# Second MLP matmul phase: when the hidden-feature tiles are loaded and where the f accumulator tiles are declared, under the 41-slot 'ts' tag

A Trainium2 kernel in Tile, reviewed for correctness before it was run.

## The reference

~~~python
import math
import jax
import jax.numpy as jnp
from jax import lax
import numpy as np
D_MODEL = 1024
BATCH = 1
SEQ = 2048
DEPTH = 1
GRID_W = 64
CTX_LEN = 256
N_MIXERS = 4
D_FF = 4 * D_MODEL
N_MOD = 6
EPS = 1e-6
CONV_W = 3
HG_HEAD_DIM = 128
HG_HEADS = D_MODEL // HG_HEAD_DIM
HG_CHUNK = 32
S5_GROUP = 16
S5_GROUPS = D_MODEL // S5_GROUP
S5_STATE = 64
S5_DT_MIN = 1e-3
S5_DT_MAX = 1e-1
NA_HEADS = 16
NA_HEAD_DIM = D_MODEL // NA_HEADS
NA_ROWS = 8
NA_COLS = 16
NA_STRIP = 2 * NA_COLS
kernel_name = 'hybrid_interleaved_dit_block'
def _layers_of(mixer):
    return len(range(mixer, DEPTH, N_MIXERS))
def rmsnorm(x, g):
    xf = x.astype(jnp.float32)
    y = xf * lax.rsqrt(jnp.mean(xf * xf, axis=-1, keepdims=True) + EPS)
    return (y * g.astype(jnp.float32)).astype(x.dtype)
def modulate(h, shift, scale):
    return h * (1 + scale) + shift
def squared_relu_mlp(h, w_in, w_out):
    return jnp.square(jax.nn.relu(h @ w_in)) @ w_out
def depthwise_conv3(u, w):
    return lax.conv_general_dilated(u, w.astype(u.dtype)[:, None, :], window_strides=(1,),
                                    padding=((1, 1),), dimension_numbers=('NWC', 'WIO', 'NWC'),
                                    feature_group_count=u.shape[-1])
def short_gated_conv(h, w_in, conv_w, w_out):
    b_gate, c_gate, v = jnp.split(h @ w_in, 3, axis=-1)
    return (b_gate * depthwise_conv3(c_gate * v, conv_w)) @ w_out
def gla_chunked(q, k, v, log_f, s0):
    bsz, seq, nh, dk = q.shape
    dv = v.shape[-1]
    nc = seq // HG_CHUNK
    def chunks(t):
        return t.reshape(bsz, nc, HG_CHUNK, nh, t.shape[-1]).transpose(1, 0, 3, 2, 4)
    qc, kc, vc = chunks(q.astype(jnp.float32)), chunks(k.astype(jnp.float32)), chunks(v)
    b = jnp.cumsum(chunks(log_f.astype(jnp.float32)), axis=3)
    b_mid = b[:, :, :, HG_CHUNK // 2 - 1:HG_CHUNK // 2]
    b_last = b[:, :, :, -1:]
    scores = jnp.einsum('nbhtk,nbhsk->nbhts', qc * jnp.exp(b - b_mid), kc * jnp.exp(b_mid - b))
    prefix = jnp.tril(jnp.ones((HG_CHUNK, HG_CHUNK), dtype=bool))
    o_intra = jnp.einsum('nbhts,nbhsv->nbhtv', jnp.where(prefix, scores, 0.0), vc)
    q_out = qc * jnp.exp(b)
    k_state = kc * jnp.exp(b_last - b)
    decay_chunk = jnp.exp(b_last[:, :, :, 0, :])
    def step(s, xs):
        q_o, k_s, v_s, a = xs
        o = jnp.einsum('bhtk,bhkv->bhtv', q_o, s)
        s = a[..., None] * s + jnp.einsum('bhtk,bhtv->bhkv', k_s, v_s)
        return s, o
    s_fin, o_inter = lax.scan(step, s0, (q_out, k_state, vc, decay_chunk))
    o = (o_intra + o_inter).transpose(1, 0, 3, 2, 4).reshape(bsz, seq, nh, dv)
    return o, s_fin
def hgrn2_mixer(h_ctx, h_lat, w_in, lower_bound, g_norm, w_out, ctx_out):
    bsz = h_lat.shape[0]
    s0 = jnp.zeros((bsz, HG_HEADS, HG_HEAD_DIM, HG_HEAD_DIM), jnp.float32)
    def heads(t):
        return t.reshape(*t.shape[:2], HG_HEADS, HG_HEAD_DIM)
    def forget(t):
        f = lower_bound + (1 - lower_bound) * jax.nn.sigmoid(t.astype(jnp.float32))
        return heads(1 - f), heads(jnp.log(f))
    def project(h):
        q, inp, gate, f_fwd, f_bwd = jnp.split(h @ w_in, 5, axis=-1)
        return heads(q), heads(inp), gate, forget(f_fwd), forget(f_bwd)
    def flip(t):
        return t[:, ::-1]
    qc, vc, gc, (kcf, lcf), (kcb, lcb) = project(h_ctx)
    ql, vl, gl, (klf, llf), (klb, llb) = project(h_lat)
    oc_f, st_f = gla_chunked(qc, kcf, vc, lcf, s0)
    ol_f, _ = gla_chunked(ql, klf, vl, llf, st_f)
    oc_b, st_b = gla_chunked(flip(qc), flip(kcb), flip(vc), flip(lcb), s0)
    ol_b, _ = gla_chunked(flip(ql), flip(klb), flip(vl), flip(llb), st_b)
    def readout(o, gate):
        o = rmsnorm(o, g_norm.reshape(HG_HEADS, HG_HEAD_DIM))
        o = o.reshape(*o.shape[:2], D_MODEL).astype(gate.dtype)
        return (o * jax.nn.silu(gate)) @ w_out
    y_lat = readout(ol_f + flip(ol_b), gl)
    y_ctx = readout(oc_f + flip(oc_b), gc) if ctx_out else None
    return y_ctx, y_lat
def s5_discretise(lam_re, lam_im, log_dt, b_re, b_im):
    lam_re = jnp.minimum(lam_re.astype(jnp.float32), -1e-4)
    lam_im = lam_im.astype(jnp.float32)
    dt = jnp.exp(log_dt.astype(jnp.float32))[:, None]
    mag = jnp.exp(lam_re * dt)
    a_re, a_im = mag * jnp.cos(lam_im * dt), mag * jnp.sin(lam_im * dt)
    den = lam_re * lam_re + lam_im * lam_im
    f_re = ((a_re - 1) * lam_re + a_im * lam_im) / den
    f_im = (a_im * lam_re - (a_re - 1) * lam_im) / den
    b_re, b_im = b_re.astype(jnp.float32), b_im.astype(jnp.float32)
    bb_re = f_re[..., None] * b_re - f_im[..., None] * b_im
    bb_im = f_re[..., None] * b_im + f_im[..., None] * b_re
    return a_re, a_im, bb_re, bb_im
def s5_scan(bu_re, bu_im, a_re, a_im, init, reverse):
    if init is not None:
        i_re, i_im = init
        first = -1 if reverse else 0
        bu_re = bu_re.at[:, first].add(a_re * i_re - a_im * i_im)
        bu_im = bu_im.at[:, first].add(a_re * i_im + a_im * i_re)
    seq = bu_re.shape[1]
    a_seq_re = jnp.broadcast_to(a_re, (1, seq) + a_re.shape)
    a_seq_im = jnp.broadcast_to(a_im, (1, seq) + a_im.shape)
    def combine(e1, e2):
        a1r, a1i, b1r, b1i = e1
        a2r, a2i, b2r, b2i = e2
        return (a2r * a1r - a2i * a1i, a2r * a1i + a2i * a1r,
                a2r * b1r - a2i * b1i + b2r, a2r * b1i + a2i * b1r + b2i)
    _, _, x_re, x_im = lax.associative_scan(combine, (a_seq_re, a_seq_im, bu_re, bu_im),
                                            axis=1, reverse=reverse)
    return x_re, x_im
def s5_mixer(h_ctx, h_lat, lam_re, lam_im, log_dt, b_re, b_im, c_re, c_im, d_skip, w_glu, ctx_out):
    def grouped(h):
        return h.reshape(*h.shape[:2], S5_GROUPS, S5_GROUP).astype(jnp.float32)
    u_c, u_l = grouped(h_ctx), grouped(h_lat)
    d = d_skip.reshape(S5_GROUPS, S5_GROUP).astype(jnp.float32)
    y_c, y_l = d * u_c, d * u_l
    for direction in range(2):
        reverse = direction == 1
        a_re, a_im, bb_re, bb_im = s5_discretise(lam_re[direction], lam_im[direction],
                                                 log_dt[direction], b_re, b_im)
        cr, ci = c_re[direction].astype(jnp.float32), c_im[direction].astype(jnp.float32)
        def drive(u):
            return (jnp.einsum('bsgc,gnc->bsgn', u, bb_re), jnp.einsum('bsgc,gnc->bsgn', u, bb_im))
        def readout(xr, xi):
            return jnp.einsum('bsgn,gcn->bsgc', xr, cr) - jnp.einsum('bsgn,gcn->bsgc', xi, ci)
        xc_re, xc_im = s5_scan(*drive(u_c), a_re, a_im, None, reverse)
        end = 0 if reverse else -1
        xl_re, xl_im = s5_scan(*drive(u_l), a_re, a_im, (xc_re[:, end], xc_im[:, end]), reverse)
        y_l = y_l + readout(xl_re, xl_im)
        if ctx_out:
            y_c = y_c + readout(xc_re, xc_im)
    def glu(y):
        z = jax.nn.gelu(y.reshape(*y.shape[:2], D_MODEL)).astype(w_glu.dtype)
        val, gate = jnp.split(z @ w_glu, 2, axis=-1)
        return val * jax.nn.sigmoid(gate)
    return (glu(y_c) if ctx_out else None), glu(y_l)
def neighbourhood_attention(h_ctx, h_lat, w_qkv, rpb, w_out, ctx_out):
    bsz, seq, _ = h_lat.shape
    rows = seq // GRID_W
    kr = min(NA_ROWS, rows)
    n_cb = GRID_W // NA_COLS
    n_loc = kr * NA_STRIP
    scale = NA_HEAD_DIM ** -0.5
    def heads(t):
        return t.reshape(*t.shape[:2], NA_HEADS, NA_HEAD_DIM)
    q_l, k_l, v_l = (heads(t) for t in jnp.split(h_lat @ w_qkv, 3, axis=-1))
    k_c, v_c = (heads(t) for t in jnp.split(h_ctx @ w_qkv[:, D_MODEL:], 2, axis=-1))
    r = jnp.arange(rows)
    key_rows = jnp.clip(r - kr // 2, 0, rows - kr)[:, None] + jnp.arange(kr)
    qcol = (jnp.arange(n_cb) * NA_COLS)[:, None] + jnp.arange(NA_COLS)
    key_cols = (jnp.clip(jnp.arange(n_cb) * NA_COLS - NA_COLS // 2, 0, GRID_W - NA_STRIP)[:, None]
                + jnp.arange(NA_STRIP))
    q_start = jnp.clip(qcol - NA_COLS // 2, 0, GRID_W - NA_COLS)[..., None]
    kcol = key_cols[:, None, :]
    in_win = jnp.tile((kcol >= q_start) & (kcol < q_start + NA_COLS), (1, 1, kr))
    dr = key_rows - r[:, None] + (NA_ROWS - 1)
    dc = jnp.clip(kcol - qcol[..., None], 1 - NA_COLS, NA_COLS - 1) + (NA_COLS - 1)
    bias = rpb[:, dr[:, None, None, :, None], dc[None, :, :, None, :]]
    bias = bias.reshape(NA_HEADS, rows, n_cb, NA_COLS, n_loc).astype(jnp.float32)
    def gather(t):
        g = t.reshape(bsz, rows, GRID_W, NA_HEADS, NA_HEAD_DIM)
        g = g[:, key_rows[:, None, :, None], key_cols[None, :, None, :]]
        return g.reshape(bsz, rows, n_cb, n_loc, NA_HEADS, NA_HEAD_DIM)
    q_b = q_l.reshape(bsz, rows, n_cb, NA_COLS, NA_HEADS, NA_HEAD_DIM)
    k_win, v_win = gather(k_l), gather(v_l)
    s_loc = jnp.einsum('brjqhd,brjkhd->bhrjqk', q_b, k_win).astype(jnp.float32) * scale + bias
    s_loc = jnp.where(in_win, s_loc, -jnp.inf)
    s_ctx = jnp.einsum('brjqhd,bkhd->bhrjqk', q_b, k_c).astype(jnp.float32) * scale
    p = jax.nn.softmax(jnp.concatenate([s_loc, s_ctx], axis=-1), axis=-1).astype(v_l.dtype)
    o = (jnp.einsum('bhrjqk,brjkhd->brjqhd', p[..., :n_loc], v_win)
         + jnp.einsum('bhrjqk,bkhd->brjqhd', p[..., n_loc:], v_c))
    y_lat = o.reshape(bsz, seq, D_MODEL) @ w_out
    y_ctx = None
    if ctx_out:
        q_c = heads(h_ctx @ w_qkv[:, :D_MODEL])
        s_cc = jnp.einsum('bqhd,bkhd->bhqk', q_c, k_c).astype(jnp.float32) * scale
        p_cc = jax.nn.softmax(s_cc, axis=-1).astype(v_c.dtype)
        o_c = jnp.einsum('bhqk,bkhd->bqhd', p_cc, v_c)
        y_ctx = o_c.reshape(bsz, h_ctx.shape[1], D_MODEL) @ w_out
    return y_ctx, y_lat
def setup_inputs(seed: int = 0) -> dict:
    key = jax.random.key(seed)
    keys = iter(jax.random.split(key, 32))
    f32 = jnp.float32
    def normal(shape, std):
        return jax.random.normal(next(keys), shape, f32) * std
    n_a, n_b, n_c, n_d = (_layers_of(m) for m in range(N_MIXERS))
    d = D_MODEL
    lam_shape = (n_c, 2, S5_GROUPS, S5_STATE)
    return {
        'x': normal((BATCH, SEQ, d), 1.0),
        'c': normal((BATCH, d), 1.0),
        'ctx': normal((BATCH, CTX_LEN, d), 1.0),
        'c_ctx': normal((d,), 1.0),
        'ada_w': normal((DEPTH, d, N_MOD * d), 0.5 * d ** -0.5),
        'ada_b': normal((DEPTH, N_MOD * d), 0.02),
        'norm_gains': 1.0 + normal((DEPTH, 4, d), 0.02),
        'mlp_w_in': normal((DEPTH, d, D_FF), d ** -0.5),
        'mlp_w_out': normal((DEPTH, D_FF, d), D_FF ** -0.5),
        'sc_w_in': normal((n_a, d, 3 * d), d ** -0.5),
        'sc_conv': normal((n_a, CONV_W, d), CONV_W ** -0.5),
        'sc_w_out': normal((n_a, d, d), d ** -0.5),
        'hg_w_in': normal((n_b, d, 5 * d), d ** -0.5),
        'hg_lower_bound': normal((DEPTH, d), 0.1),
        'hg_norm': 1.0 + normal((n_b, d), 0.02),
        'hg_w_out': normal((n_b, d, d), d ** -0.5),
        's5_lam_re': -0.5 + normal(lam_shape, 0.01),
        's5_lam_im': math.pi * jnp.arange(S5_STATE, dtype=f32) + normal(lam_shape, 0.01),
        's5_log_dt': jax.random.uniform(next(keys), (n_c, 2, S5_GROUPS), f32,
                                        math.log(S5_DT_MIN), math.log(S5_DT_MAX)),
        's5_b_re': normal((n_c, S5_GROUPS, S5_STATE, S5_GROUP), (2 * S5_GROUP) ** -0.5),
        's5_b_im': normal((n_c, S5_GROUPS, S5_STATE, S5_GROUP), (2 * S5_GROUP) ** -0.5),
        's5_c_re': normal((n_c, 2, S5_GROUPS, S5_GROUP, S5_STATE), (2 * S5_STATE) ** -0.5),
        's5_c_im': normal((n_c, 2, S5_GROUPS, S5_GROUP, S5_STATE), (2 * S5_STATE) ** -0.5),
        's5_d': normal((n_c, d), 1.0),
        's5_w_glu': normal((n_c, d, 2 * d), d ** -0.5),
        'na_w_qkv': normal((n_d, d, 3 * d), d ** -0.5),
        'na_rpb': normal((n_d, NA_HEADS, 2 * NA_ROWS - 1, 2 * NA_COLS - 1), 0.1),
        'na_w_out': normal((n_d, d, d), d ** -0.5),
    }
def reference(x, c, ctx, c_ctx, ada_w, ada_b, norm_gains, mlp_w_in, mlp_w_out,
              sc_w_in, sc_conv, sc_w_out, hg_w_in, hg_lower_bound, hg_norm, hg_w_out,
              s5_lam_re, s5_lam_im, s5_log_dt, s5_b_re, s5_b_im, s5_c_re, s5_c_im, s5_d, s5_w_glu,
              na_w_qkv, na_rpb, na_w_out):
    lb_all = jnp.cumsum(jax.nn.softmax(hg_lower_bound.astype(jnp.float32), axis=0), axis=0)
    lb_all = lb_all - lb_all[0]
    h_lat, h_ctx = x, ctx
    for i in range(DEPTH):
        kind, j = i % N_MIXERS, i // N_MIXERS
        ctx_out = i < DEPTH - 1
        mod_lat = [m[:, None, :] for m in jnp.split(jax.nn.silu(c) @ ada_w[i] + ada_b[i], N_MOD, axis=-1)]
        mod_ctx = jnp.split(jax.nn.silu(c_ctx) @ ada_w[i] + ada_b[i], N_MOD, axis=-1)
        g_pre, g_post, g_pre_ff, g_post_ff = norm_gains[i]
        a_lat = modulate(rmsnorm(h_lat, g_pre), mod_lat[0], mod_lat[1])
        a_ctx = modulate(rmsnorm(h_ctx, g_pre), mod_ctx[0], mod_ctx[1]) if (ctx_out or kind != 0) else None
        if kind == 0:
            y_lat = short_gated_conv(a_lat, sc_w_in[j], sc_conv[j], sc_w_out[j])
            y_ctx = short_gated_conv(a_ctx, sc_w_in[j], sc_conv[j], sc_w_out[j]) if ctx_out else None
        elif kind == 1:
            y_ctx, y_lat = hgrn2_mixer(a_ctx, a_lat, hg_w_in[j], lb_all[i], hg_norm[j], hg_w_out[j], ctx_out)
        elif kind == 2:
            y_ctx, y_lat = s5_mixer(a_ctx, a_lat, s5_lam_re[j], s5_lam_im[j], s5_log_dt[j], s5_b_re[j],
                                    s5_b_im[j], s5_c_re[j], s5_c_im[j], s5_d[j], s5_w_glu[j], ctx_out)
        else:
            y_ctx, y_lat = neighbourhood_attention(a_ctx, a_lat, na_w_qkv[j], na_rpb[j], na_w_out[j], ctx_out)
        h_lat = h_lat + mod_lat[2] * rmsnorm(y_lat.astype(h_lat.dtype), g_post)
        if ctx_out:
            h_ctx = h_ctx + mod_ctx[2] * rmsnorm(y_ctx.astype(h_ctx.dtype), g_post)
        f_lat = squared_relu_mlp(modulate(rmsnorm(h_lat, g_pre_ff), mod_lat[3], mod_lat[4]), mlp_w_in[i], mlp_w_out[i])
        h_lat = h_lat + mod_lat[5] * rmsnorm(f_lat.astype(h_lat.dtype), g_post_ff)
        if ctx_out:
            f_ctx = squared_relu_mlp(modulate(rmsnorm(h_ctx, g_pre_ff), mod_ctx[3], mod_ctx[4]), mlp_w_in[i], mlp_w_out[i])
            h_ctx = h_ctx + mod_ctx[5] * rmsnorm(f_ctx.astype(h_ctx.dtype), g_post_ff)
    return h_lat
_drawn_inputs = setup_inputs
def setup_inputs(seed=0):
    import zlib
    import numpy as np
    out = dict(_drawn_inputs(seed))
    spreads = {}
    factors = {'norm_gains': 3.828}
    for name, (base, spread) in spreads.items():
        noise = np.random.default_rng([zlib.crc32(name.encode()), seed]).standard_normal(out[name].shape)
        drawn = base * np.exp(spread * noise) if base else spread * noise
        out[name] = jnp.asarray(drawn.astype(out[name].dtype))
    for name, factor in factors.items():
        out[name] = (out[name] * factor).astype(out[name].dtype)
    return out
~~~

## The kernel before

This version deadlocked:

~~~text
DeadlockException: Deadlock detected!
Tile h3_2_8722 (needed by I-8723, InstDMACopy from kernel.py::312) is waiting for a slot of tag 'ts' of pool 'work' (bufs=41); all of that tag's slots are held by f0_0_8340, f0_1_8460, f0_2_8580, f0_4_8341, f0_5_8461, f0_6_8581, h0_0_8700, h0_1_8115, h0_1_8708, h0_2_8117, h0_2_8710, h0_3_8131, h0_4_8133, h0_5_8147, h0_6_8149, h1_0_8702, h1_1_8119, h1_1_8712, h1_2_8121, h1_2_8714, h1_3_8135, h1_4_8137, h1_5_8151, h1_6_8153, h2_0_8704, h2_1_8123, h2_1_8716, h2_2_8125, h2_2_8718, h2_3_8139, h2_4_8141, h2_5_8155, h2_6_8157, h3_0_8706, h3_1_8127, h3_1_8720, h3_2_8129, h3_3_8143, h3_4_8145, h3_5_815 [cut]
Tile wf0_1_1_x1_8830 (needed by I-8832, InstDMACopy from kernel.py::329) is waiting for a slot of tag 'wf' of pool 'work' (bufs=4); all of that tag's slots are held by wf0_1_0_x0_8653, wf0_1_0_x1_8654, wf0_1_0_xs_8772, wf0_1_1_x0_8829.
Tile wf0_1_0_s12_lo_8779 (needed by I-8781, InstTensorTensor from kernel.py::97) is waiting for a slot of tag 'wr' of pool 'work' (bufs=7); all of that tag's slots are held by wf0_0_3_a2_hi_8649, wf0_0_3_a2_lo_8650, wf0_0_3_s12_hi_8602, wf0_0_3_s12_lo_8603, wf0_0_3_s34_hi_8683, wf0_0_3_s34_lo_8684, wf0_1_0_s12_hi_8778.
If the tiles on a line above must be live at the same time, raise bufs= for their tag or give some of them another tag.
  line 545, in kernel: with _tile.TileContext(nc, schedule_with_timeline_sim=True) as tc:
~~~

~~~python
from contextlib import ExitStack
import numpy as _np
import concourse.bass as bass
import concourse.tile as tile
from concourse import mybir
from concourse._compat import with_exitstack
F32 = mybir.dt.float32
F32R = mybir.dt.float32r
AF = mybir.ActivationFunctionType
ALU = mybir.AluOpType
P = 128
D = 1024
SEQ = 2048
DFF = 4096
KT = D // P
TB = 512
NB = SEQ // TB
KP = KT // 2
NS = NB // 2
NCH = DFF // D
EPS = 1e-6
PRODUCTS = (("a", "11", "11"), ("b", "S1", "T1"), ("a", "S2", "T2"), ("c", "12", "21"), ("a", "S3", "T3"),
            ("b", "S4", "22"), ("a", "22", "T4"))
TARGETS = ((0, 0, True), (1, 1, True), (0, 1, True), (0, 0, False), (1, 1, False), (0, 1, False), (1, 0, True))
@with_exitstack
def conv_block_kernel(ctx: ExitStack, tc: tile.TileContext, xt, c, cols, ada, w_first, w_sci, w_sco, w_in, w_out,
                      out):
    nc = tc.nc
    const = ctx.enter_context(tc.tile_pool(name="const", bufs=1))
    work = ctx.enter_context(tc.tile_pool(name="work", bufs=2))
    psum = ctx.enter_context(tc.tile_pool(name="psum", bufs=1, space=bass.MemoryType.PSUM))
    dram = ctx.enter_context(tc.tile_pool(name="dram", bufs=1, space=bass.MemoryType.DRAM))
    bufs = {"ts": 41, "wf": 4, "wr": 7}
    def sbuf(shape, dtype, tag, n, name):
        return work.tile(shape, dtype, tag=tag, bufs=n, name=name)
    def pair(name, tag="ts", dtype=F32):
        return sbuf([P, 2, TB], dtype, tag, bufs[tag], name)
    open_pairs = {}
    def half(kind, name):
        t = open_pairs.pop(kind, None)
        if t is not None:
            return t[:, 1]
        t = open_pairs[kind] = pair(name)
        return t[:, 0]
    def tmp_tile(name):
        return half("tmp", name)
    def stat_tile(name):
        return half("stat", name)
    def y_tiles(name):
        pairs = [pair(f"{name}_{i}") for i in range(KT // 2)]
        return [t[:, s] for t in pairs for s in range(2)]
    def load(src, name, tag="ts"):
        t = pair(name, tag)
        nc.sync.dma_start(t, src)
        return t
    def dram_pair(name):
        return dram.tile([P, 2, TB], F32, name=name)
    def halves(src, name, tag):
        hi, lo = pair(f"{name}_hi", tag, F32R), pair(f"{name}_lo", tag, F32R)
        split(hi, lo, src)
        return hi, lo
    def flat(t):
        return t.rearrange("p s n -> p (s n)")
    def acc_bank(name):
        return psum.tile([P, TB], F32, tag="acc", bufs=6, name=name)
    def tp_bank(name):
        return psum.tile([P, TB], F32, tag="tp", bufs=2, name=name)
    h_buf = [[dram_pair(f"hb{s}_{k}") for k in range(KT)] for s in range(NS)]
    r_buf = [dram_pair(f"rb{s}") for s in range(NS)]
    c_sb = flat(pair("c_sb"))
    nc.sync.dma_start(c_sb, bass.AP(tensor=c.tensor, offset=c.offset, ap=[[0, P], [1, D]]))
    xt0 = [load(xt[0, i], f"xt0_{i}") for i in range(KT // 2)]
    cols_sb = const.tile([P, 13, KT], F32, name="cols_sb")
    nc.sync.dma_start(cols_sb, cols)
    gain_sb, adab_sb, convw_sb = cols_sb[:, 0:4], cols_sb[:, 4:10], cols_sb[:, 10:13]
    onesf = const.tile([P, P], F32, name="onesf")
    nc.vector.memset(onesf, 1.0)
    zeros = tmp_tile("zeros")
    nc.vector.memset(zeros, 0.0)
    ones = const.tile([P, P], F32R, name="ones")
    nc.vector.tensor_copy(ones, onesf)
    silu = flat(pair("silu"))
    nc.scalar.activation(silu, c_sb, AF.Sigmoid)
    nc.vector.tensor_mul(silu, silu, c_sb)
    root_warm = const.tile([P, 1], F32, name="root_warm")
    nc.scalar.activation(root_warm, silu[:, 0:1], AF.Abs_reciprocal_sqrt)
    sb1 = const.tile([P, 2, KT], F32, name="sb1")
    nc.vector.tensor_scalar(sb1, adab_sb[:, 1:5:3, :], 1.0, None, op0=ALU.add)
    mods = const.tile([P, 6, KT], F32, name="mods")
    sh1, sc1, G2, sh2, sc2, G5 = (mods[:, m] for m in range(6))
    ucarry = const.tile([P, KT, 3], F32, name="ucarry")
    warm = acc_bank("warm")
    for i in range(5):
        nc.tensor.matmul(warm, onesf, zeros, start=True, stop=True)
    def split(dst_hi, dst_lo, src, eng=nc.vector):
        nc.scalar.copy(dst_hi, src)
        eng.tensor_sub(dst_lo, src, dst_hi.bitcast(F32))
    def load_weights(src, name, n=D, eng=nc.vector):
        raw, hi, lo = flat(pair(f"{name}_raw", "wf")), *(flat(pair(f"{name}_{x}", "wr", F32R)) for x in ("hi", "lo"))
        nc.sync.dma_start(raw[:, :n], src)
        split(hi[:, :n], lo[:, :n], raw[:, :n], eng)
        return hi, lo
    def terms(lhs, rhs):
        (lh, ll), (rh, rl) = lhs, rhs
        return (lh, rh), (lh, rl), (ll, rh)
    def mm3(ps, lhs, rhs, first, last):
        for i, (l, r) in enumerate(terms(lhs, rhs)):
            nc.tensor.matmul(ps, l, r, start=first and i == 0, stop=last and i == 2)
    def project(w, a, ps, ts=slice(0, TB)):
        for k in range(len(a)):
            s = slice(k * P, (k + 1) * P)
            mm3(ps, (w[0][:, s], w[1][:, s]), (a[k][0][:, ts], a[k][1][:, ts]), k == 0, k == len(a) - 1)
    class RootMean:
        def __init__(self, name, n=TB, apart=0, eng=nc.vector):
            self.name, self.n, self.acc, self.eps = name, n, None, EPS * D / P
            self.left, self.apart, self.eng = apart, None, eng
        def add(self, src):
            self.left -= 1
            sq = stat_tile(f"{self.name}_sq")[:, :self.n]
            nc.scalar.activation(sq, src, AF.Square)
            if self.left == 0:
                self.apart = sq
            elif self.acc is None:
                self.acc = sq
            elif self.eps:
                nc.vector.scalar_tensor_tensor(self.acc, sq, self.eps, self.acc, op0=ALU.add, op1=ALU.add)
                self.eps = 0
            else:
                self.eng.tensor_add(self.acc, self.acc, sq)
        def rows(self):
            name, n = self.name, self.n
            ps = tp_bank(f"{name}_ps")[:, :n]
            t = pair(f"{name}_parts", "ts", F32R)
            hi, lo = t[:, 0], t[:, 1]
            split(hi, lo, self.acc)
            nc.tensor.matmul(ps, ones, hi, start=True, stop=False)
            nc.tensor.matmul(ps, ones, lo, start=False, stop=True)
            return self.rows_of(ps)
        def sums(self):
            ps = tp_bank(f"{self.name}_ps")[:, :self.n]
            nc.tensor.matmul(ps, onesf, self.acc, start=True, stop=False)
            nc.tensor.matmul(ps, onesf, self.apart, start=False, stop=True)
            return ps
        def rows_of(self, ps):
            name, n = self.name, self.n
            v, c = stat_tile(f"{name}_v")[:, :n], stat_tile(f"{name}_c")[:, :n]
            nc.scalar.activation(c, ps, AF.Abs_reciprocal_sqrt, scale=1.0 / D)
            nc.vector.scalar_tensor_tensor(v, ps, -0.5 / D, c, op0=ALU.mult, op1=ALU.mult)
            nc.vector.tensor_mul(v, v, c)
            r = half("row", f"{name}_r")[:, :n]
            self.last = nc.vector.scalar_tensor_tensor(r, v, 1.5, c, op0=ALU.add, op1=ALU.mult)
            return r
    def scaled(src, k, r, sc, name):
        v = tmp_tile(f"{name}_v")
        return v, nc.vector.scalar_tensor_tensor(v, src, sc[:, k:k + 1], r, op0=ALU.mult, op1=ALU.mult).ins
    def shifted(v, k, sh, name):
        t = pair(f"{name}_parts", "ts", F32R)
        hi, lo = t[:, 0], t[:, 1]
        nc.scalar.activation(hi, v, AF.Identity, bias=sh[:, k:k + 1])
        nc.vector.scalar_tensor_tensor(lo, v, sh[:, k:k + 1], hi.bitcast(F32), op0=ALU.add, op1=ALU.subtract)
        return hi, lo
    def modulated(src, k, r, sc, sh, name):
        return shifted(scaled(src, k, r, sc, name)[0], k, sh, name)
    def mod_sum(m, j, t):
        nc.sync.dma_start(t, ada[m, j])
        nc.vector.scalar_tensor_tensor(t, t, 1.0, silu, op0=ALU.mult, op1=ALU.mult, accum_out=mods[:, m, j:j + 1])
    def mod_tile(j):
        for m in range(2):
            mod_sum(m, j, flat(pair(f"ada{j}_{m}")))
        s = slice(j, j + 1)
        nc.vector.tensor_add(sh1[:, s], sh1[:, s], adab_sb[:, 0, s])
        nc.vector.scalar_tensor_tensor(sc1[:, s], sc1[:, s], sb1[:, 0, s], gain_sb[:, 0, s], op0=ALU.add, op1=ALU.mult)
    def mod_rest(m):
        for j in range(KT):
            mod_sum(m, j, flat(pair(f"adar{m}_{j}", "wf")))
            yield
        d = mods[:, m]
        if m == 3:
            nc.vector.tensor_add(d, d, adab_sb[:, 3])
        elif m == 4:
            nc.vector.tensor_add(d, d, sb1[:, 1])
            nc.vector.tensor_mul(d, d, gain_sb[:, 2])
        else:
            nc.vector.tensor_add(d, d, adab_sb[:, m])
            nc.vector.tensor_mul(d, d, gain_sb[:, 1 if m == 2 else 3])
        yield
    gated, parts = {}, {}
    def gate_split(q, j):
        t = pair(f"gs{q}_{j}", "ts", F32R)
        gh, gl = t[:, 0], t[:, 1]
        split(gh, gl, gated.pop((q, j)))
        parts[q, j] = gh, gl
    def gate(q, j, pc, pv, pb):
        cs = tmp_tile(f"cs{q}_{j}")
        nc.scalar.copy(cs, pc)
        n = TB + 3
        u = sbuf([P, n], F32, "cu", 2, f"u{q}_{j}")
        b = sbuf([P, n], F32, "cb", 2, f"b{q}_{j}")
        if q == 0:
            nc.vector.memset(u[:, 0:2], 0.0)
        else:
            nc.vector.tensor_copy(u[:, 0:2], ucarry[:, j, 0:2])
            nc.vector.tensor_copy(b[:, 0:1], ucarry[:, j, 2:3])
        nc.vector.tensor_mul(u[:, 2:2 + TB], cs, pv)
        nc.scalar.copy(b[:, 1:1 + TB], pb)
        lo, hi = (1 if q == 0 else 0), TB
        if q == NB - 1:
            nc.vector.memset(u[:, 2 + TB:3 + TB], 0.0)
            hi = TB + 1
        else:
            nc.vector.tensor_copy(ucarry[:, j, 0:2], u[:, TB:TB + 2])
            nc.vector.tensor_copy(ucarry[:, j, 2:3], b[:, TB:TB + 1])
        t = sbuf([P, n], F32, "ct", 1, f"t{q}_{j}")
        nc.vector.tensor_scalar(t[:, lo:hi], u[:, lo + 1:hi + 1], convw_sb[:, 1, j:j + 1], None, op0=ALU.mult)
        nc.vector.scalar_tensor_tensor(t[:, lo:hi], u[:, lo:hi], convw_sb[:, 0, j:j + 1], t[:, lo:hi],
                                       op0=ALU.mult, op1=ALU.add)
        nc.vector.scalar_tensor_tensor(t[:, lo:hi], u[:, lo + 2:hi + 2], convw_sb[:, 2, j:j + 1], t[:, lo:hi],
                                       op0=ALU.mult, op1=ALU.add)
        if q > 0:
            nc.vector.tensor_mul(gated[q - 1, j][:, TB - 1:TB], t[:, 0:1], b[:, 0:1])
            gate_split(q - 1, j)
        if j % 2 == 0:
            t2 = pair(f"g{q}_{j}")
            gated[q, j], gated[q, j + 1] = t2[:, 0], t2[:, 1]
        g = gated[q, j]
        nc.vector.tensor_mul(g[:, 0:hi - 1], t[:, 1:hi], b[:, 1:hi])
    def conv_in(q, a, js=range(KT)):
        for j in js:
            ps = []
            for m in range(3):
                w = load_weights(w_sci[j, m], f"wc{q}_{j}_{m}")
                ps.append(acc_bank(f"c{q}_{j}_{m}"))
                project(w, a, ps[m])
            for _ in range(3):
                next(background, None)
            gate(q, j, *ps)
    def conv_out(q):
        g = [parts.pop((q, k)) for k in range(KT)]
        y, ssy = y_tiles(f"y{q}"), RootMean(f"ry{q}")
        for j in range(KT):
            w = load_weights(w_sco[j], f"wo{q}_{j}")
            ps = acc_bank(f"y{q}_{j}_ps")
            project(w, g, ps)
            nc.scalar.copy(y[j], ps)
            ssy.add(y[j])
        r = ssy.rows()
        ssh = RootMean(f"rh{q}")
        for i in range(KT // 2):
            xr = load(xt[q, i], f"xr{q}_{i}")
            for s in range(2):
                j = 2 * i + s
                nc.vector.scalar_tensor_tensor(y[j], y[j], G2[:, j:j + 1], r, op0=ALU.mult, op1=ALU.mult)
                nc.vector.tensor_add(xr[:, s], y[j], xr[:, s])
                ssh.add(xr[:, s])
                nc.gpsimd.dma_start(h_buf[q // 2][j][:, q % 2], xr[:, s])
        nc.gpsimd.dma_start(r_buf[q // 2][:, q % 2], ssh.rows())
    def m_of(s):
        r = load(r_buf[s], f"r2_{s}")
        res = []
        for k in range(KT):
            v = load(h_buf[s][k], f"hm{s}_{k}")
            hi, lo = pair(f"m{s}_{k}_hi", "ts", F32R), pair(f"m{s}_{k}_lo", "ts", F32R)
            nc.vector.scalar_tensor_tensor(v, v, sc2[:, k:k + 1], r, op0=ALU.mult, op1=ALU.mult)
            nc.scalar.activation(hi, v, AF.Identity, bias=sh2[:, k:k + 1])
            nc.vector.scalar_tensor_tensor(lo, v, sh2[:, k:k + 1], hi.bitcast(F32), op0=ALU.add, op1=ALU.subtract)
            res.append((hi, lo))
        return res
    h_store = [[[[dram_pair(f"hs{s}_{ch}_{kp}_{i}") for i in range(7)] for kp in range(KP)] for ch in range(NCH)]
               for s in range(NS)]
    def features(y, name, to):
        y0, y2, y3 = y
        y1 = pair(f"{name}_y1")
        nc.vector.tensor_sub(y1[:, 0], y0[:, 1], y0[:, 0])
        nc.vector.tensor_sub(y2[:, 1], y3[:, 0], y0[:, 1])
        nc.vector.tensor_sub(y1[:, 1], y3[:, 0], y1[:, 0])
        nc.vector.tensor_sub(y3[:, 1], y2[:, 0], y1[:, 1])
        t = pair(f"{name}_11", "ts", F32R)
        split(t[:, 0], t[:, 1], y0[:, 0])
        tiles = [t]
        for i, x in enumerate((y1, y2, y3)):
            tiles += halves(x, f"{name}_{i}", "ts")
        for i, t in enumerate(tiles):
            nc.sync.dma_start(to[i], t.bitcast(F32))
    def hidden(s, ch, kp, m):
        name = f"{s}_{ch}_{kp}"
        w = []
        for h in range(2):
            raw = load(w_in[ch, kp, :, 2 * h:2 * h + 2], f"wi{name}_{h}", "wf")
            w.append(halves(raw, f"wi{name}_{h}", "wr"))
        e = [pair(f"e{name}_{i}") for i in range(3)]
        for i in range(2):
            for q in range(2):
                ps = acc_bank(f"hid{name}_{i}_{q}")
                for k in range(KT):
                    cs = slice(k % KP * P, (k % KP + 1) * P)
                    mm3(ps, tuple(t[:, i, cs] for t in w[k // KP]), tuple(t[:, q] for t in m[k]), k == 0, k == KT - 1)
                nc.scalar.activation(e[0][:, q] if i == 0 else e[1 + q][:, 0], ps, AF.Relu)
        for t in (e[0], e[1][:, 0], e[2][:, 0]):
            nc.scalar.activation(t, t, AF.Square)
        features(e, f"h{name}", h_store[s][ch][kp])
    def one(res, name, t):
        res[name] = t[:, 0], t[:, 1]
    def two(res, names, tiles):
        for i, n in enumerate(names):
            res[n] = tuple(t[:, i] for t in tiles)
    def load_hidden(s, ch):
        tiles = [[None] * 7 for _ in range(KP)]
        for group in ((0,), (1, 2), (3, 4), (5, 6)):
            for kp in range(KP):
                for i in group:
                    t = tiles[kp][i] = pair(f"h{kp}_{i}", "ts", F32R)
                    nc.gpsimd.dma_start(t, h_store[s][ch][kp][i].bitcast(F32R))
        sets = []
        for x in tiles:
            res = {}
            one(res, "11", x[0])
            for i, names in enumerate((("T1", "T2"), ("21", "T3"), ("22", "T4"))):
                two(res, names, x[1 + 2 * i:3 + 2 * i])
            sets.append(res)
        return sets
    def lone(src, name, tag):
        t = pair(name, tag, F32R)
        split(t[:, 0], t[:, 1], src)
        return t
    WEIGHTS = ("11",), ("S1", "S2"), ("12", "22"), ("S3", "S4")
    def weights(src, name, res):
        x0, xa = (pair(f"{name}_x{i}", "wf") for i in range(2))
        nc.sync.dma_start(x0, src[:, 0:2])
        nc.sync.dma_start(xa, src[:, 2:4])
        yield
        xs = pair(f"{name}_xs", "wf")
        nc.vector.tensor_add(xs[:, 0], x0[:, 1], xa[:, 1])
        nc.vector.tensor_sub(xs[:, 1], xs[:, 0], x0[:, 0])
        tiles = [lone(x0[:, 0], f"{name}_11", "wr")]
        one(res, "11", tiles[0])
        tiles += halves(xs, f"{name}_s12", "wr")
        two(res, WEIGHTS[1], tiles[1:3])
        yield
        nc.vector.tensor_sub(xs[:, 0], x0[:, 0], x0[:, 1])
        nc.vector.tensor_sub(xs[:, 1], xa[:, 0], xs[:, 1])
        yield
        tiles += halves(xa, f"{name}_a2", "wr")
        two(res, WEIGHTS[2], tiles[3:5])
        yield
        tiles += halves(xs, f"{name}_s34", "wr")
        two(res, WEIGHTS[3], tiles[5:7])
        yield
    def product(a, b, e, name, add, between):
        banks = {}
        for m, ((bank, an, bn), (i, j, first)) in enumerate(zip(PRODUCTS, TARGETS)):
            new = bank not in banks
            if new:
                banks[bank] = psum.tile([P, TB], F32, tag="acc", bufs=6, name=f"{name}_{bank}")
            ps = banks[bank]
            for kp in range(KP):
                cs = slice(kp * P, (kp + 1) * P)
                (lh, ll), (rh, rl) = a[an], b[kp][bn]
                for n, (l, r) in enumerate(((lh, rh), (lh, rl), (ll, rh))):
                    nc.tensor.matmul(ps, l[:, cs], r, start=new and kp == 0 and n == 0,
                                     stop=kp == KP - 1 and n == 2, skip_group_check=True)
            dst = e[1 + j][:, 0] if i and len(e) == 3 else e[i][:, j]
            with tc.high_priority():
                if first and not add:
                    nc.scalar.copy(dst, ps)
                else:
                    nc.vector.tensor_add(dst, ps, dst)
            between(m)
    class PairRootMean:
        def __init__(self, name):
            self.name, self.acc, self.eps = name, None, EPS * D / P
        def add(self, x):
            sq = pair(f"{self.name}_sq")
            nc.scalar.activation(sq, x, AF.Square)
            if self.acc is None:
                self.acc = sq
            elif self.eps:
                nc.vector.scalar_tensor_tensor(self.acc, sq, self.eps, self.acc, op0=ALU.add, op1=ALU.add)
                self.eps = 0
            else:
                nc.vector.tensor_add(self.acc, self.acc, sq)
        def rows(self):
            r, v = pair(f"{self.name}_r"), pair(f"{self.name}_v")
            hi, lo = halves(self.acc, self.name, "ts")
            for i in range(2):
                ps = tp_bank(f"{self.name}_ps{i}")
                nc.tensor.matmul(ps, ones, hi[:, i], start=True, stop=False)
                nc.tensor.matmul(ps, ones, lo[:, i], start=False, stop=True)
                nc.scalar.activation(r[:, i], ps, AF.Abs_reciprocal_sqrt, scale=1.0 / D)
                nc.vector.scalar_tensor_tensor(v[:, i], ps, -0.5 / D, r[:, i], op0=ALU.mult, op1=ALU.mult)
                nc.vector.tensor_mul(v[:, i], v[:, i], r[:, i])
                nc.vector.scalar_tensor_tensor(r[:, i], v[:, i], 1.5, r[:, i], op0=ALU.add, op1=ALU.mult)
            return r
    f_buf = [dram_pair(f"fb{k}") for k in range(KT)]
    def finish(s, f, ss):
        r = ss.rows()
        for k in range(KT):
            h = load(h_buf[s][k], f"hr{s}_{k}")
            t = f[k] if s else load(f_buf[k], f"fr{k}")
            nc.vector.scalar_tensor_tensor(t, t, G5[:, k:k + 1], r, op0=ALU.mult, op1=ALU.mult)
            nc.vector.tensor_add(h, t, h)
            nc.sync.dma_start(out[s, k], h)
            yield
    def x_rows(q):
        ss = RootMean(f"rx{q}")
        for i in range(KT // 2):
            t = load(xt[q, i], f"xs{q}_{i}")
            for h in range(2):
                ss.add(t[:, h])
        return ss.rows()
    def a_of(q, r):
        res = []
        for i in range(KT // 2):
            t = load(xt[q, i], f"xt{q}_{i}")
            for h in range(2):
                k = 2 * i + h
                res.append(modulated(t[:, h], k, r, sc1, sh1, f"a{q}_{k}"))
        return res
    background = (s for m in (2, 3, 4, 5) for s in mod_rest(m))
    ps, ss = tp_bank("rx0_ps"), RootMean("rx0")
    for i in range(KT // 2):
        sq = [stat_tile(f"rx0_{i}_{h}") for h in range(2)]
        nc.scalar.activation(sq[0], xt0[i][:, 0], AF.Square)
        if i < KT // 2 - 1:
            nc.scalar.activation(sq[1], xt0[i][:, 1], AF.Square)
        else:
            nc.vector.tensor_mul(sq[1], xt0[i][:, 1], xt0[i][:, 1])
        nc.vector.scalar_tensor_tensor(sq[0], sq[1], ss.eps * 2 / KT, sq[0], op0=ALU.add, op1=ALU.add)
        nc.tensor.matmul(ps, onesf, sq[0], start=i == 0, stop=i == KT // 2 - 1)
    r = ss.rows_of(ps)
    a, ps, first = [], [acc_bank(f"c0_{i}") for i in range(6)], None
    for k in range(KT):
        with tc.issue_after(first) if k else ExitStack():
            mod_tile(k)
        v, ins = scaled(xt0[k // 2][:, k % 2], k, r, sc1, f"a0_{k}")
        first = first or ins
        a.append(shifted(v, k, sh1, f"a0_{k}"))
        w = load_weights(w_first[k], f"w0_{k}", 6 * P, nc.gpsimd)
        for t in range(3):
            for i in range(6):
                s = slice(i * P, (i + 1) * P)
                l, m = terms((w[0][:, s], w[1][:, s]), a[k])[t]
                nc.tensor.matmul(ps[i], l, m, start=k == 0 and t == 0, stop=k == KT - 1 and t == 2)
    for j in range(2):
        gate(0, j, *ps[3 * j:3 * j + 3])
    conv_in(0, a, range(2, 5))
    r = x_rows(1)
    conv_in(0, a, range(5, 7))
    a1 = a_of(1, r)
    conv_in(0, a, range(7, 8))
    for q in range(1, NB):
        a = a1
        conv_in(q, a, range(4))
        if q < NB - 1:
            r = x_rows(q + 1)
        conv_in(q, a, range(4, 8))
        if q < NB - 1:
            a1 = a_of(q + 1, r)
        else:
            for j in range(KT):
                gate_split(q, j)
            m = m_of(0)
        for _ in background:
            pass
        conv_out(q - 1)
    conv_out(NB - 1)
    def run_makers(makers, i):
        def between(m):
            if m in (0, 1, 3, 5):
                next(makers[i + 1], None)
            if m == 3:
                next(makers[i + 2], None)
        return between
    rest = iter(())
    for s in range(NS):
        for ch in range(NCH):
            for kp in range(KP):
                if s and (ch, kp) == (0, 2):
                    rest = finish(0, f, ss)
                hidden(s, ch, kp, m)
                if (ch, kp) == (NCH - 1, KP - 2):
                    h = load_hidden(s, 0)
                if (ch, kp) > (1, 0):
                    next(rest, None)
        for _ in rest:
            pass
        units = [(ch, jp) for ch in range(NCH) for jp in range(KP)]
        ws = [{} for _ in units]
        makers = [weights(w_out[jp, ch], f"wf{s}_{ch}_{jp}", w) for (ch, jp), w in zip(units, ws)] + [iter(())] * 2
        for _ in range(5):
            next(makers[0])
        next(makers[1])
        f, ss = {}, PairRootMean(f"rf{s}")
        for i, (ch, jp) in enumerate(units):
            js = jp, jp + KP
            if ch == 0:
                for j in js:
                    f[j] = pair(f"f{s}_{j}")
            e = [f[j] for j in js]
            product(ws[i], h, e, f"f{s}_{ch}_{jp}", ch > 0, run_makers(makers, i))
            if ch == NCH - 1:
                for j in js:
                    ss.add(f[j])
                    if s == 0:
                        nc.sync.dma_start(f_buf[j], f[j])
            if jp == KP - 2:
                if ch < NCH - 1:
                    h_next = load_hidden(s, ch + 1)
                elif s < NS - 1:
                    m = m_of(s + 1)
            if jp == KP - 1:
                h = h_next
    for _ in finish(NS - 1, f, ss):
        pass
_INS = ["xt", "c", "cols", "ada", "w_first", "w_sci", "w_sco", "w_in", "w_out"]
def _layout(i):
    sci = i["sc_w_in"][0].reshape(KT, P, 3, KT, P)[:, :, [1, 2, 0]]
    return {
        "xt": i["x"][0].T.reshape(KT // 2, 2, P, NB, TB).transpose(3, 0, 2, 1, 4),
        "c": i["c"],
        "cols": _np.concatenate([i["norm_gains"][0], i["ada_b"][0].reshape(6, D), i["sc_conv"][0]])
                   .reshape(13, KT, P).transpose(2, 0, 1),
        "ada": i["ada_w"][0].T.reshape(6, KT, P, D),
        "w_first": sci[:, :, :, :2].transpose(0, 1, 3, 2, 4).reshape(KT, P, 6 * P),
        "w_sci": sci.transpose(3, 2, 1, 0, 4).reshape(KT, 3, P, D),
        "w_sco": i["sc_w_out"][0].reshape(KT, P, KT, P).transpose(2, 1, 0, 3).reshape(KT, P, D),
        "w_in": i["mlp_w_in"][0].reshape(2, KP, P, NCH, 2, KP, P).transpose(3, 5, 2, 0, 4, 1, 6)
                 .reshape(NCH, KP, P, 4, TB),
        "w_out": i["mlp_w_out"][0].reshape(NCH, 2, KP, P, 2, KP, P).transpose(5, 0, 3, 1, 4, 2, 6)
                  .reshape(KP, NCH, P, 4, TB),
    }
def kernel(**inputs):
    import concourse.bacc as _bacc
    import concourse.tile as _tile
    from concourse.bass_utils import run_bass_kernel_spmd as _run
    nc = _bacc.Bacc("TRN2", target_bir_lowering=False, num_devices=1, dynamic_dma_scratch_size=1024)
    laid = _layout({k: _np.asarray(v) for k, v in inputs.items()
                    if k in ("x", "c", "ada_w", "ada_b", "norm_gains", "mlp_w_in", "mlp_w_out", "sc_w_in", "sc_conv",
                             "sc_w_out")})
    arrays, args = {}, []
    for name in _INS:
        a = _np.ascontiguousarray(laid[name])
        arrays[f"in_{name}_dram"] = a
        args.append(nc.dram_tensor(f"in_{name}_dram", a.shape, F32, kind="ExternalInput").ap())
    args.append(nc.dram_tensor("out_0_dram", (NS, KT, P, 2, TB), F32, kind="ExternalOutput").ap())
    with _tile.TileContext(nc, schedule_with_timeline_sim=True) as tc:
        conv_block_kernel(tc, *args)
    r = _run(nc, [arrays], core_ids=[0])
    y = _np.asarray(r.results[0]["out_0_dram"])
    return y.transpose(0, 3, 4, 1, 2).reshape(1, SEQ, D)
~~~

## The change

The change aims to remove a slot deadlock between the hidden-feature tiles and the output accumulators, which share tag `ts`. The eight `f` accumulators are now requested together before the unit loop, so that they have their places before any prefetch of the next chunk. The first chunk's `load_hidden(s, 0)` moves from inside the hidden loop to the start of the second phase, after the last `hidden` call, so it no longer competes with the `m` tiles. The prefetch of chunk `ch + 1` stays one unit ahead of its use.

~~~diff
--- before.py
+++ after.py
@@ -476,10 +476,8 @@
             for kp in range(KP):
                 if s and (ch, kp) == (0, 2):
                     rest = finish(0, f, ss)
                 hidden(s, ch, kp, m)
-                if (ch, kp) == (NCH - 1, KP - 2):
-                    h = load_hidden(s, 0)
                 if (ch, kp) > (1, 0):
                     next(rest, None)
         for _ in rest:
             pass
@@ -488,14 +486,12 @@
         makers = [weights(w_out[jp, ch], f"wf{s}_{ch}_{jp}", w) for (ch, jp), w in zip(units, ws)] + [iter(())] * 2
         for _ in range(5):
             next(makers[0])
         next(makers[1])
-        f, ss = {}, PairRootMean(f"rf{s}")
+        h = load_hidden(s, 0)
+        f, ss = [pair(f"f{s}_{j}") for j in range(KT)], PairRootMean(f"rf{s}")
         for i, (ch, jp) in enumerate(units):
             js = jp, jp + KP
-            if ch == 0:
-                for j in js:
-                    f[j] = pair(f"f{s}_{j}")
             e = [f[j] for j in js]
             product(ws[i], h, e, f"f{s}_{ch}_{jp}", ch > 0, run_makers(makers, i))
             if ch == NCH - 1:
                 for j in js:
~~~

## The check

The check is the build for the chip, then a run in the instruction-level simulator with its race detector on. The run must end, and the outputs must be finite and agree with the reference within bounds. The ways it can end:

A. it passes
B. a data race: two accesses to the same memory (SBUF, PSUM or DRAM) that nothing orders, a PSUM bank conflict among them
C. a semaphore race: a wait that different increments can meet, or an increment or clear that is not ordered with a wait and can change what the wait sees
D. deadlock or hang: instructions wait on each other for ever, whether the build finds the cycle, the simulator stops, or the run times out
E. NaN or inf turns up in an output or on the way
F. wrong values: finite, but they differ from the reference by more than the check allows
G. a read of memory that was never written or still holds another tile's data, or an access out of bounds
H. the build refuses the kernel: no space, an operand or instruction that the hardware rules do not allow, or a check of the builder such as low-precision accumulation
I. the chip stops the program with an error

## The review, before the run

**Slot budget in the second phase.** `ts` has 41 slots. One `load_hidden` set is 4 kp × 7 = 28 tiles, and `f` is 8 tiles, so 36 are steady and 5 are spare. The next chunk's 28 tiles can only enter as old ones retire. That works only if the current unit's products can run without needing a new `ts` slot.

**Least trusted place: `f, ss = [pair(f"f{s}_{j}") for j in range(KT)], ...`.** `pair` only calls `work.tile`. A tile gets its slot at its first write, and tiles of one tag take slots in the order in which the code first writes them. No memset or copy touches `f` here. The first write of `f[j]` is still `nc.scalar.copy(dst, ps)` inside `product` with `ch == 0`. For `f[3]` and `f[7]` that is unit (0, 3).

The prefetch `h_next = load_hidden(s, ch + 1)` runs at `jp == KP - 2`, after unit (0, 2) and before unit (0, 3). So all 28 new h tiles still precede `f[3]` and `f[7]` in the `ts` order, as before the change.

**Working it through for s = 0, ch = 0:**
- After unit (0, 2), 28 old h tiles and 6 f tiles (0, 4, 1, 5, 2, 6) are held. That is 34, with 7 free.
- New h tiles take the 7: four of group `(0,)`, then three of group `(1, 2)`.
- In unit (0, 3), product 0 reads the last use of the old "11" tiles, freeing 4. New h tiles take those, so 11 are placed and `h3_2` is next.
- Product 1 (S1, T1) can run in bank b. It does not free old tiles 1 and 2, because T2 in product 2 reads them too.
- Product 2 writes bank "a" again, so it must wait for product 0's `nc.scalar.copy(dst, ps)` into `f[3][:, 0]`.
- That copy needs a slot for `f[3]`, which queues behind `h3_2` and the remaining new tiles.
- `h3_2` needs an old tile from groups 1 to 3. Tiles 1 and 2 wait for product 2. Tiles 3 and 4 also serve T3 in product 4 on bank a, and tiles 5 and 6 serve T4 in product 6 on bank a.

The held count is 24 old + 11 new + 6 f = 41, and the cycle closes. This matches the earlier report: `h3_2` waiting, with f 0, 1, 2, 4, 5, 6 held and f 3 and 7 absent. The `wf` and `wr` waits in that report follow from the same stall. `tc.high_priority()` around the copy was already present and does not change the first-write order.

**The moved `load_hidden(s, 0)`.** It now follows every `hidden`, so the `m` and `e` tiles are written earlier and can retire. This is safe and does not alter the state at unit (0, 2). The old position was not the blocking point either: the four `hidden` groups fit the six acc banks, so `m` could retire.

**Other points checked:**
- Later prefetches (ch 1, 2) find all of `f` already written, so products can drain old h tiles with 5 spare slots.
- `m_of(s + 1)` at the last chunk is safe for the same reason.
- `f` as a list serves `f[j]` and `finish(0, f, ss)` unchanged.
- Three acc banks per product out of six leave room.
- Bank a's shared sums rely on the copy being ordered before product 2, which Tile's tracking supplies.
- Arithmetic, layouts and DRAM staging are untouched.

A first write such as a memset of all eight f tiles before the loop, or a separate tag for `f`, would break the cycle.

Chances: A 4%, B 1%, C 0.5%, D 91%, E 0.5%, F 1%, G 0.5%, H 1%, I 0.5%.

Forecast: D

## The result

The version deadlocked.

~~~text
DeadlockException: Deadlock detected!
Tile wf0_1_1_x1_8830 (needed by I-8832, InstDMACopy from kernel.py::329) is waiting for a slot of tag 'wf' of pool 'work' (bufs=4); all of that tag's slots are held by wf0_1_0_x0_8655, wf0_1_0_x1_8656, wf0_1_0_xs_8772, wf0_1_1_x0_8829.
Tile h3_2_8724 (needed by I-8725, InstDMACopy from kernel.py::312) is waiting for a slot of tag 'ts' of pool 'work' (bufs=41); all of that tag's slots are held by f0_0_8340, f0_1_8341, f0_2_8342, f0_4_8344, f0_5_8345, f0_6_8346, h0_0_8702, h0_1_8292, h0_1_8710, h0_2_8294, h0_2_8712, h0_3_8308, h0_4_8310, h0_5_8324, h0_6_8326, h1_0_8704, h1_1_8296, h1_1_8714, h1_2_8298, h1_2_8716, h1_3_8312, h1_4_8314, h1_5_8328, h1_6_8330, h2_0_8706, h2_1_8300, h2_1_8718, h2_2_8302, h2_2_8720, h2_3_8316, h2_4_8318, h2_5_8332, h2_6_8334, h3_0_8708, h3_1_8304, h3_1_8722, h3_2_8306, h3_3_8320, h3_4_8322, h3_5_833 [cut]
Tile wf0_1_0_s12_lo_8779 (needed by I-8781, InstTensorTensor from kernel.py::97) is waiting for a slot of tag 'wr' of pool 'work' (bufs=7); all of that tag's slots are held by wf0_0_3_a2_hi_8651, wf0_0_3_a2_lo_8652, wf0_0_3_s12_hi_8604, wf0_0_3_s12_lo_8605, wf0_0_3_s34_hi_8685, wf0_0_3_s34_lo_8686, wf0_1_0_s12_hi_8778.
If the tiles on a line above must be live at the same time, raise bufs= for their tag or give some of them another tag.
  line 541, in kernel: with _tile.TileContext(nc, schedule_with_timeline_sim=True) as tc:
~~~

## The repair

A later version passed the same check. Against the failing version:

~~~diff
--- before.py
+++ after.py
@@ -328,17 +328,17 @@
         nc.sync.dma_start(x0, src[:, 0:2])
         nc.sync.dma_start(xa, src[:, 2:4])
         yield
+        tiles = [lone(x0[:, 0], f"{name}_11", "wr")]
+        one(res, "11", tiles[0])
+        yield
         xs = pair(f"{name}_xs", "wf")
         nc.vector.tensor_add(xs[:, 0], x0[:, 1], xa[:, 1])
         nc.vector.tensor_sub(xs[:, 1], xs[:, 0], x0[:, 0])
-        tiles = [lone(x0[:, 0], f"{name}_11", "wr")]
-        one(res, "11", tiles[0])
         tiles += halves(xs, f"{name}_s12", "wr")
         two(res, WEIGHTS[1], tiles[1:3])
         yield
         nc.vector.tensor_sub(xs[:, 0], x0[:, 0], x0[:, 1])
         nc.vector.tensor_sub(xs[:, 1], xa[:, 0], xs[:, 1])
-        yield
         tiles += halves(xa, f"{name}_a2", "wr")
         two(res, WEIGHTS[2], tiles[3:5])
         yield
@@ -415,6 +415,7 @@
                 k = 2 * i + h
                 res.append(modulated(t[:, h], k, r, sc1, sh1, f"a{q}_{k}"))
         return res
+    later = {}
     background = (s for m in (2, 3, 4, 5) for s in mod_rest(m))
     ps, ss = tp_bank("rx0_ps"), RootMean("rx0")
     for i in range(KT // 2):
@@ -458,16 +459,18 @@
         else:
             for j in range(KT):
                 gate_split(q, j)
-            m = m_of(0)
+            later["m"] = m_of(0)
         for _ in background:
             pass
         conv_out(q - 1)
     conv_out(NB - 1)
-    def run_makers(makers, i):
+    def run_makers(makers, i, then):
         def between(m):
-            if m in (0, 1, 3, 5):
+            if m == 1 and then:
+                then()
+            if m in (1, 3, 5, 6):
                 next(makers[i + 1], None)
-            if m == 3:
+            if m == 5:
                 next(makers[i + 2], None)
         return between
     rest = iter(())
@@ -476,7 +479,7 @@
             for kp in range(KP):
                 if s and (ch, kp) == (0, 2):
                     rest = finish(0, f, ss)
-                hidden(s, ch, kp, m)
+                hidden(s, ch, kp, later["m"])
                 if (ch, kp) > (1, 0):
                     next(rest, None)
         for _ in rest:
@@ -487,24 +490,23 @@
         for _ in range(5):
             next(makers[0])
         next(makers[1])
-        h = load_hidden(s, 0)
+        later["h"] = load_hidden(s, 0)
         f, ss = [pair(f"f{s}_{j}") for j in range(KT)], PairRootMean(f"rf{s}")
+        def fetch():
+            if ch < NCH - 1:
+                later["h"] = load_hidden(s, ch + 1)
+            elif s < NS - 1:
+                later["m"] = m_of(s + 1)
         for i, (ch, jp) in enumerate(units):
+            h = later["h"]
             js = jp, jp + KP
             e = [f[j] for j in js]
-            product(ws[i], h, e, f"f{s}_{ch}_{jp}", ch > 0, run_makers(makers, i))
+            product(ws[i], h, e, f"f{s}_{ch}_{jp}", ch > 0, run_makers(makers, i, fetch if jp == KP - 1 else None))
             if ch == NCH - 1:
                 for j in js:
                     ss.add(f[j])
                     if s == 0:
                         nc.sync.dma_start(f_buf[j], f[j])
-            if jp == KP - 2:
-                if ch < NCH - 1:
-                    h_next = load_hidden(s, ch + 1)
-                elif s < NS - 1:
-                    m = m_of(s + 1)
-            if jp == KP - 1:
-                h = h_next
     for _ in finish(NS - 1, f, ss):
         pass
 _INS = ["xt", "c", "cols", "ada", "w_first", "w_sci", "w_sco", "w_in", "w_out"]
~~~

## Which parts matter

Each of these was run through the same check:

- only the part of the repair at lines 418 to 418 (from `background = (s for m in (2, 3, 4, 5) for s in mod_rest(m))`) of the failing version: deadlocked, as before
- the repair without its part at lines 479 to 479 (from `hidden(s, ch, kp, m)`) of the failing version: was refused by the build ("IndexError: too many indices for AP: access pattern is 0-dimensional, but 2 were indexed /   line 544, in kernel: conv_block_kernel(tc, *args) /   line 482, in conv_block_kernel: hidden(s, ch, kp, m)")

## Why

**Names.** A hidden tile is called `h{kp}_{i}` with no chunk in its name. In the failing version `load_hidden(s, 0)` stands just before `f`. So the h tiles numbered below `f0_0_8340`, such as `h3_2_8306`, are chunk 0, and those around 8702 to 8724 are the next load, chunk 1. That load is issued at `if jp == KP - 2:`, after unit (0, 2). `wf0_1_0_xs_8772`, made in unit (0, 3) after product 0, has a higher number, which fits.

**Code order.**
1. `load_hidden(s, 0)` writes the 28 old tiles.
2. Units (0, 0) to (0, 2) first write f 0, 4, 1, 5, 2, 6.
3. `h_next = load_hidden(s, ch + 1)` writes 28 new tiles.
4. Unit (0, 3) reads the old tiles and first writes f 3 in product 0 and f 7 in product 1.

The new line `f, ss = [pair(f"f{s}_{j}") for j in range(KT)]` changes step 4 in nothing. It only declares the tiles, and a slot goes out at the first write, in code order of first writes.

**Count.** Before the prefetch 28 + 6 = 34 slots are held, so seven new tiles enter. Product 0 of unit (0, 3) uses up the four old `_0` tiles, so four more enter. Now 24 old, 11 new and 6 f tiles hold 41 slots, and `h3_2` is next. The printed list agrees as far as it goes (its end is cut): it is sorted, and f0_3 and f0_7 are missing.

**Cycle.** The DMA into the new `h3_2` comes earlier in the code than unit (0, 3). It waits for an old tile, whose last readers are products 2, 4 and 6 of that unit (for old tiles 1 and 2, 3 and 4, 5 and 6). Product 2 accumulates in bank "a" and must follow `nc.scalar.copy(dst, ps)` of product 0. That copy writes f 3, whose slot comes only after `h3_2` and the rest of the load. Product 5 is stuck likewise on bank "b" behind f 7. Product 3 may run in bank "c", but old tiles 3 and 4 are also read by product 4 on bank "a".

The other two lines follow. The `wr` slots hold the six remaining weight tiles of unit (0, 3), which waits on its products, plus `wf0_1_0_s12_hi`. The `11` tile of unit (1, 0) is absent, presumably because that unit's product 0 had its inputs and ran ahead. The `wf` tiles of (1, 0) wait for those `wr` slots.

**Repair.** By the count above, the effective lines are `if m == 1 and then: then()` and `fetch if jp == KP - 1 else None`, with the old `if jp == KP - 2:` block removed. The prefetch now follows the copies of products 0 and 1 in unit (ch, 3), so f 3 and f 7 are first written before any new h tile. Then 24 old and 8 f tiles hold 32 slots and every old tile can drain without a further `ts` slot. This is a cure: no slot count or check is altered.

`later`, `later["m"]` and `h = later["h"]` are plumbing for a load issued inside `product`. The run without the `hidden(..., later["m"])` line shows only that: `m` then names the operand left by `l, m = terms(...)`, hence the IndexError. The run with only the part at line 418 deadlocked as before.

**Not settled.** No run isolates the moved prefetch from the reordered `weights` yields and the new maker steps (1, 3, 5, 6). By the count, the move alone breaks this cycle (not run). The old maker order served units (0, 0) to (0, 2) without stalling. Whether a later stage, such as `m_of(s + 1)` at its old place, would also stall is not shown, since the build stopped first.

## On a chip

No chip program came of this version: the exception is raised when the build leaves `TileContext`. The cycle is nevertheless real for this order and 41 slots, not a quirk of the checker. The Trainium skill's page "Debugging Trainium Hangs" lists an unsatisfiable set of dependencies as a usual cause of hangs, but no chip run is shown.

## The review in hindsight

The review was right in letter and cause. The deciding step was: "`pair` only calls `work.tile`. A tile gets its slot at its first write". It then found that the first writes of f 3 and f 7 still follow the prefetch, so the visible move of the declarations could not change the `ts` order.

The count of 24 old + 11 new + 6 f = 41, with `h3_2` as the next tile, matches the tool's list as far as it is printed. The bank "a" dependency of product 2 on product 0's copy was the link that closed the cycle. The repair leaves that dependency in place and breaks another link of the cycle, the wait of f 3 and f 7 behind the prefetch for their slots.

One gap remains: "The `wf` and `wr` waits in that report follow from the same stall" was stated without being walked. Counting the seven `wr` holders, six of them from unit (0, 3), would have supported it from the first report. The claim that `m_of(s + 1)` at its old place is safe was never tested, as the build did not get past this stall. The two cures it proposes, a memset of `f` or a tag of its own, were not run either.

## What to carry to other kernels

When a change moves `tile()` calls to settle who gets slots first, look for the first writes instead: if the first writes of that tag keep their order in the code, so does the slot order. For a prefetch that shares a tag with accumulators, list the first writes in code order and count slots at the moment the prefetch begins. Check each tile of that tag that the current consumer must still write for the first time: if it comes after the prefetch and the free slots run out before its turn, the old tiles may never drain. If a deadlock report returns with the same waiter and the same holders, the edit has most likely not touched the cycle.
